# A change to a kernel

A Trainium2 kernel in Tile. Each change is traced through the code before it is run; then its result is given, and at the end why.

## The inputs

From the reference program:

~~~python
D_MODEL = 1024
BATCH = 1
SEQ = 1024
DEPTH = 1
CONV_WIDTH = D_MODEL
CONV_K = 3
N_Q_HEADS = 16
N_KV_HEADS = 4
HEAD_DIM = 64
ATTN_WIDTH = N_Q_HEADS * HEAD_DIM
KV_WIDTH = N_KV_HEADS * HEAD_DIM
WINDOW = 128
BLOCK = 128
N_BRANCHES = 2
EPS = 1e-6
NEG_INF = -1e30
IN_SIZES = (CONV_WIDTH, CONV_WIDTH, CONV_WIDTH, CONV_WIDTH,
            ATTN_WIDTH, KV_WIDTH, KV_WIDTH, ATTN_WIDTH,
            N_BRANCHES * D_MODEL)
IN_COLS = sum(IN_SIZES)
SPLIT_POINTS = tuple(int(c) for c in np.cumsum(IN_SIZES)[:-1])
N_MEM = 256
MIX_WIDTH = D_MODEL
POOL_WIDTH = MIX_WIDTH // 2
POOL_GROUPS = 4
POOL_GROUP_DIM = POOL_WIDTH // POOL_GROUPS
POOL_WINDOWS = (2, 4, 8, 16)
GLA_VALUE_WIDTH = MIX_WIDTH - POOL_WIDTH
GLA_KEY_WIDTH = GLA_VALUE_WIDTH // 2
GLA_HEADS = 4
GLA_DK = GLA_KEY_WIDTH // GLA_HEADS
GLA_DV = GLA_VALUE_WIDTH // GLA_HEADS
GLA_GATE_RANK = 16
GLA_GATE_NORMALIZER = 16.0
GLA_CHUNK = 64
OFF_Q = POOL_WIDTH
OFF_K = OFF_Q + GLA_KEY_WIDTH
XATTN_HEADS = 4
def setup_inputs(seed=0):
    out = dict(first_inputs(seed))
    for name, value in second_inputs(seed + 1).items():
        if name != "x":
            out[name + "_2"] = value
    return out
def setup_inputs(seed=0):
    import zlib
    import numpy as np
    out = dict(_drawn_inputs(seed))
    spreads = {}
    factors = {'q_norm_g': 8.0,
     'k_norm_g': 8.0,
     'sinks': 25.643,
     'gate_b': 8.0,
     'gk_b_2': 3.309,
     'gla_norm_w_2': 3.01,
     'norm_xattn_w_2': 8.0,
     'norm_mem_w_2': 7.201,
     'ffn_conv_b_2': 46.766,
     'norm_ffn_w_2': 8.0}
    for name, (base, spread) in spreads.items():
        noise = np.random.default_rng([zlib.crc32(name.encode()), seed]).standard_normal(out[name].shape)
        drawn = base * np.exp(spread * noise) if base else spread * noise
        out[name] = __import__('jax').numpy.asarray(drawn.astype(out[name].dtype))
    for name, factor in factors.items():
        out[name] = (out[name] * factor).astype(out[name].dtype)
    return out
~~~

## The kernel

This version passes the check below. Parts that the changes do not touch are left out, as marked.

~~~python
import numpy as np
from contextlib import ExitStack
import concourse.bass as bass
import concourse.tile as tile
from concourse import mybir
F32 = mybir.dt.float32
F32R = mybir.dt.float32r
U8 = mybir.dt.uint8
AF = mybir.ActivationFunctionType
ALU = mybir.AluOpType
AX = mybir.AxisListType
P = 128
D = 1024
NT = 1024
HT = 512
KT = 8
EPS = 1e-6
DFF = 2816
NFF = DFF // P
FF_GROUPS = ((0, 7), (7, 14), (14, 18), (18, 22))
POOL_WINDOWS = (2, 4, 8, 16)
VEC = {}
def _vec_layout():
    n = 0
    for name, w in (
        ("norm_g", 8), ("gate_b", 16), ("conv_w", 24), ("q_norm_g", 1), ("k_norm_g", 1),
        ("norm_mix", 8), ("pool_scale", 4), ("gk_b", 2), ("gla_norm", 1),
        ("norm_x", 8), ("norm_mem", 8), ("norm_ffn", 8),
        ("ffn_w", 132), ("ffn_b", 44), ("norm_fin", 8), ("sinks", 16),
    ):
        VEC[name] = n
        n += w
    VEC["_n"] = n
_vec_layout()
def _page_names():
# ... lines 36 to 45 left out
    names += [("wo", m) for m in range(KT)]
    names += [("glow",)]
    for p in range(2):
        names += [("q2", p), ("k2", p), ("v2", p, 0), ("v2", p, 1)]
    names += [("r2", i) for i in range(4)]
    names += [("p2", i) for i in range(4)]
# ... lines 52 to 61 left out
PAGES = _page_names()
PAGE = {n: i for i, n in enumerate(PAGES)}
def _stream():
    st = [("v", 0), ("v", 1)]
# ... lines 66 to 74 left out
    st += [("wo", m) for m in range(KT)] * 2
    st += [("glow",), ("p2", 0)]
    for p in range(2):
        st += [("q2", p), ("k2", p), ("v2", p, 0), ("v2", p, 1)]
    st += [("r2", 0), ("r2", 1), ("p2", 1), ("p2", 2), ("r2", 2), ("p2", 3), ("r2", 3)]
    st += [("wo2", m) for m in range(KT)] * 2
# ... lines 81 to 84 left out
    for g, (a, b) in enumerate(FF_GROUPS):
        for f in range(a, b):
            st += [("fg", f), ("fv", f)]
            if f == a and g in (1, 2):
                st += [("fd", g - 1, m) for m in range(KT)]
    st += [("fd", 2, m) for m in range(KT)]
    st += [("fd", 3, m) for m in range(KT)]
    return st
PAGE_COLS = {"glow": 128}
def build(tc, wp, vec, xT, memT, gk2, pw, cst, out, dbg=None):
    nc = tc.nc
    es = ExitStack()
    with es:
        _body(es, tc, nc, wp, vec, xT, memT, gk2, pw, cst, out, dbg)
def _body(es, tc, nc, wp, vec, xT, memT, gk2, pw, cst, out, dbg):
    cpool = es.enter_context(tc.tile_pool(name="cpool", bufs=1))
    wpool = es.enter_context(tc.tile_pool(name="wpool", bufs=2))
    hpool = es.enter_context(tc.tile_pool(name="hpool", bufs=64))
    gpool = es.enter_context(tc.tile_pool(name="gpool", bufs=8))
    tpool = es.enter_context(tc.tile_pool(name="tpool", bufs=8))
    spool = es.enter_context(tc.tile_pool(name="spool", bufs=4))
    psum = es.enter_context(tc.tile_pool(name="psum", bufs=1, space=bass.MemoryType.PSUM))
    es.enter_context(tc.manual_schedule())
    V, S, G, T = nc.vector, nc.scalar, nc.gpsimd, nc.tensor
    cnt = [0]
    def nm(s):
        cnt[0] += 1
        return f"{s}_{cnt[0]}"
    def hp(s, dt=F32, shape=(P, HT)):
        return hpool.tile(list(shape), dt, name=nm(s), tag="hp")
    def tp(s, dt=F32, shape=(P, HT)):
        return tpool.tile(list(shape), dt, name=nm(s), tag="tp")
    def pg(s, dt=F32, shape=(P, NT)):
        return gpool.tile(list(shape), dt, name=nm(s), tag="pg")
    def sm(s, shape, bufs=4):
        return spool.tile(list(shape), F32, name=nm(s), tag=s, bufs=bufs)
    def ps(tag, shape=(P, HT)):
        return psum.tile(list(shape), F32, name=nm("ps" + tag), tag=tag,
                         bufs={"mm": 3, "s": 2, "t": 2, "o": 1}[tag])
    def f(ap):
        return ap.bitcast(F32)
    def dump(name, ap):
        if dbg is not None and name in dbg:
            nc.sync.dma_start(dbg[name], ap)
    side = []
    def tick():
        W.flush()
        for g in list(side):
            if next(g, StopIteration) is StopIteration:
                side.remove(g)
    def drain():
        while side:
            tick()
    ident = cpool.tile([P, P], F32, name="ident")
    blk2 = cpool.tile([P, 2, 32], F32, name="blk2")
    mC = cpool.tile([P, P], F32, name="mC")
    ones = mC[:, 64:128]
    iC = cpool.tile([P, 2, P], U8, name="iC")
    rcnt = cpool.tile([P, 4, 16], F32, name="rcnt")
    vt = cpool.tile([P, VEC["_n"]], F32, name="vt")
    gkw = cpool.tile([16, 256], F32, name="gkw")
    nsink = cpool.tile([P, 16], F32, name="nsink")
    mhalf = cpool.tile([P, 8], F32, name="mhalf")
    def col(name, i=0, n=1):
        c = VEC[name] + i
        return vt[:, c:c + n]
    class Page:
        def __init__(self, his, los):
            self.his, self.los, self.n = his, los, 1024 // len(his)
        def __call__(self, c, n):
            i, c = c // self.n, c % self.n
            return self.his[i][:, c:c + n], self.los[i][:, c:c + n]
    class Weights:
        def __init__(self):
            self.names = _stream()
            self.raw, self.cut = {}, {}
            self.late = []
            self.nd = self.ns = self.ng = 0
        def dma(self):
            if self.nd < len(self.names):
                name = self.names[self.nd]
                n = ncols(name)
                raw = wpool.tile([P, 1024], F32, name=nm("wr"), tag="wr")
                nc.sync.dma_start(raw[:, :n], wp[PAGE[name], :, :n])
                self.raw[self.nd] = raw
                self.nd += 1
        def pf(self, spare=False):
            if self.ns < len(self.names):
                if self.ns >= self.nd:
                    self.dma()
                n = ncols(self.names[self.ns])
                raw = self.raw.pop(self.ns)
                if spare:
                    his = [hp("wsh", F32R) for _ in range(n // HT)]
                    los = [hp("wsl", F32R) for _ in range(n // HT)]
                    for i in range(n // HT):
                        c = slice(i * HT, (i + 1) * HT)
                        S.copy(his[i], raw[:, c])
                        self.late.append((los[i], raw[:, c], his[i]))
                else:
                    hi = wpool.tile([P, 1024], F32R, name=nm("wh"), tag="wh")
                    S.copy(hi[:, :n], raw[:, :n])
                    lo = wpool.tile([P, 1024], F32R, name=nm("wl"), tag="wl")
                    self.late.append((lo[:, :n], raw[:, :n], hi[:, :n]))
                    his, los = [hi], [lo]
                self.cut[self.ns] = Page(his, los)
                self.ns += 1
                while self.nd < min(self.ns + 2, len(self.names)):
                    self.dma()
        def flush(self):
            for lo, raw, hi in self.late:
                V.tensor_tensor(lo, raw, f(hi), ALU.subtract)
            self.late = []
        def get(self, name, pf=True, deep=False):
            assert self.names[self.ng] == name, (self.names[self.ng], name)
            if self.ns == self.ng:
                self.pf()
            self.flush()
            while pf and self.ns <= self.ng + (2 if deep else 1):
                self.pf(spare=deep and self.ns % 2 == 1)
            w = self.cut.pop(self.ng)
            self.ng += 1
            return w
    W = Weights()
    def ncols(name):
        if name[0] == "fd":
            a, b = FF_GROUPS[name[1]]
            return (b - a) * P
        return PAGE_COLS.get(name[0], 1024)
    def split(src, s, lo_in=None, eng=V):
        hi, lo = hp(s + "h", F32R), (lo_in or hp)(s + "l", F32R)
        S.copy(hi, src)
        eng.tensor_tensor(lo, src, f(hi), ALU.subtract)
        return hi, lo
    def mm3(out_ap, lh, ll, rh, rl, first, last):
        T.matmul(out_ap, lh, rh, start=first, stop=False)
        T.matmul(out_ap, lh, rl, start=False, stop=False)
        T.matmul(out_ap, ll, rh, start=False, stop=last)
    def dense(w, act, h, n=HT, msz=P, mid=None):
        o = ps("mm", (P, n))
        k = len(act)
        for kt in range(k):
            ah, al = act[kt][h]
            mm3(o[:msz], *w(kt * msz, msz), ah, al, kt == 0, kt == k - 1)
            if kt == k // 2 - 1:
                tick()
                if mid is not None:
                    mid()
        return o
    def both(name, act, evac):
        w = W.get(name)
        for h in range(2):
            evac(dense(w, act, h), h)
            tick()
    def first_two(na, nb, act, ea, eb):
        a = W.get(na)
        ea(dense(a, act, 0), 0)
        tick()
        b = W.get(nb, pf=False)
        eb(dense(b, act, 0), 0)
        tick()
# ... lines 246 to 251 left out
    def tokmajor(w, act, width, evac, halves=(0, 1)):
        for h in halves:
            for t2 in range(2):
                os_ = [ps("mm", (P, width)) for _ in range(2)]
                for half in range(2):
                    for i in range(2):
                        tk = slice((t2 * 2 + i) * P, (t2 * 2 + i + 1) * P)
                        for k in range(4):
                            kt = half * 4 + k
                            ah, al = act[kt][h]
                            mm3(os_[i], ah[:, tk], al[:, tk], *w[half](k * width, width), kt == 0, kt == KT - 1)
                        if half == 1:
                            evac(os_[i], h, t2 * 2 + i)
                    tick()
                    if half == 0 and t2 == 1 and h == 1:
                        W.pf()
    class Norm:
        def __init__(self):
            self.acc = None
        def add(self, x, eng=V):
            sq = tp("sq")[:, :x.shape[-1]]
            S.activation(sq, x, AF.Square)
            if self.acc is None:
                self.acc = sq
            else:
                eng.tensor_tensor(self.acc, self.acc, sq, ALU.add)
    def rstd_cols(sqs, nt, width, tag="t"):
        st = ps(tag, (P, 4, 64))
        for i, sq in enumerate(sqs):
            for t in range(nt):
                T.matmul(st[:, t, :], sq[:, t * P:(t + 1) * P], ones, start=i + t == 0, stop=i == len(sqs) - 1,
                         skip_group_check=True)
        ms = sm("ms", (P, 8))
        V.tensor_scalar(ms[:, :nt], st[:, :nt, 63], 1.0 / width, EPS, ALU.mult, ALU.add)
        rs = sm("rs", (P, 8))
        G.tensor_tensor(rs[:, :nt], ms[:, :nt], mhalf[:, :nt], ALU.pow)
        return rs
    def bcast_cols(rs, nt, tag="t"):
        R = ps(tag)
        for t in range(nt):
            T.matmul(R[:, t * P:(t + 1) * P], rs[:, t:t + 1].to_broadcast([P, P]), ident, start=True, stop=True)
        return R
    class Splits:
        def __init__(self, pool=False):
            self.due, self.n, self.pool = None, 0, pool
        def add(self, src, dst, s, lo_in=None):
            hi, lo = hp(s + "h", F32R), (lo_in or hp)(s + "l", F32R)
            S.copy(hi, src)
            dst[0], dst[1] = hi, lo
            self.flush()
            self.due = (lo, src, hi)
        def flush(self):
            if self.due is not None:
                lo, src, hi = self.due
                eng = G if self.pool and self.n % 2 else V
                eng.tensor_tensor(lo, src, f(hi), ALU.subtract)
                self.n += 1
                self.due = None
    def norm_thread(sqs, src, gname, h, nxt, fast, wait=1):
# ... lines 311 to 316 left out
        R = bcast_cols(rs, 4)
        sp = Splits(pool=fast)
        for kt in range(KT):
# ... lines 320 to 329 left out
    def grid(n):
        return [[None, None] for _ in range(n)]
    xs = grid(KT)
    def load_x(h, kt, eng=nc.sync):
        xs[kt][h] = hp("x")
        eng.dma_start(xs[kt][h], xT[kt, :, h * HT:(h + 1) * HT])
# ... lines 336 to 347 left out
    for kt in range(KT):
        load_x(1, kt)
    nc.gpsimd.dma_start(mC, cst[:, 128:256])
    nc.gpsimd.dma_start(ident, cst[:, 0:128])
    G.memset(mhalf, -0.5)
    G.memset(blk2, 0.0)
# ... lines 354 to 358 left out
    def raw_split(kt, h):
        x, g = xs[kt][h], col("norm_g", kt)
        hi, lo = hp("xrh", F32R), hp("xrl", F32R)
        S.activation(hi, x, AF.Copy, scale=g)
        V.scalar_tensor_tensor(lo, x, g, f(hi), ALU.mult, ALU.subtract)
        nrms[h].add(x, V if h and kt % 2 else G)
        hR[kt][h] = (hi, lo)
    def k_split(i):
        for p in range(2):
            wk[p].append(split(wkr[p, i], "wk"))
    def x_thread(h):
        rx[h] = rstd_cols([nrms[h].acc], 4, D, "o")
        for _ in range(3):
            yield
        R = bcast_cols(rx[h], 4, "s")
        yield
        sp = Splits(pool=True)
        for kt in range(KT):
            t = tp("xn")
            V.scalar_tensor_tensor(t, xs[kt][h], col("norm_g", kt), R, ALU.mult, ALU.mult)
            hT[kt][h] = [None, None]
            sp.add(t, hT[kt][h], "xn")
            if kt % 2:
                yield
        sp.flush()
    kp = [(pg("kh", F32R), pg("kl", F32R)) for _ in range(2)]
    wk = [[], []]
    def k_mm(o, p, kt, h):
        wh, wl = wk[p][kt // 4]
        c = slice(kt % 4 * P, kt % 4 * P + P)
        mm3(o, wh[:, c], wl[:, c], *hR[kt][h], kt == 0, kt == KT - 1)
    def k_dense(h):
        os_ = [ps("mm") for _ in range(2)]
        if h == 0:
            for kt in range(KT):
                for p in range(2):
                    k_mm(os_[p], p, kt, h)
            for p in range(2):
                k_evac(os_[p], p, h)
        else:
            for p in range(2):
                for kt in range(KT):
                    k_mm(os_[p], p, kt, h)
                    if kt == 3:
                        tick()
                k_evac(os_[p], p, h)
                tick()
    def k_evac(o, p, h):
        kh, kl = kp[p]
        sq = tp("ksq")
        S.activation(sq, o, AF.Square)
        kg = tp("kg")
        V.tensor_scalar(kg, o, col("k_norm_g"), None, ALU.mult)
        def thread():
            yield
            if p:
                yield
            st = ps("t", (P, 4, 64))
            for t in range(4):
                T.matmul(st[:, t, :], sq[:, t * P:(t + 1) * P], blk2.rearrange("p a b -> p (a b)"), start=True, stop=True)
            yield
            ms, r2 = sm("ms", (P, 8)), sm("r2", (P, 4))
            V.scalar_tensor_tensor(r2, rx[h][:, :4], 1.0 / 64, rx[h][:, :4], ALU.mult, ALU.mult)
            V.tensor_tensor(ms.rearrange("p (a b) -> p a b", b=2), st[:, :, 0:64:32],
                            r2[:, :, None].to_broadcast([P, 4, 2]), ALU.mult)
            V.tensor_scalar(ms, ms, EPS, None, ALU.add)
            rs = sm("rs", (P, 8))
            G.tensor_tensor(rs, ms, mhalf, ALU.pow)
            G.tensor_tensor(rs.rearrange("p (a b) -> p a b", b=2), rs.rearrange("p (a b) -> p a b", b=2),
                            rx[h][:, :4, None].to_broadcast([P, 4, 2]), ALU.mult)
            yield
            rb = tp("rb")
            V.tensor_copy(rb.rearrange("p (a b) -> p a b", b=64), rs[:, :, None].to_broadcast([P, 8, 64]))
            yield
            yield
            R = ps("t")
            for t in range(4):
                T.matmul(R[:, t * P:(t + 1) * P], rb[:, t * P:(t + 1) * P], ident, start=True, stop=True)
            yield
            V.tensor_tensor(kg, kg, R, ALU.mult)
            sl = slice(h * HT, (h + 1) * HT)
            S.copy(kh[:, sl], kg)
            V.tensor_tensor(kl[:, sl], kg, f(kh[:, sl]), ALU.subtract)
        side.insert(0, thread())
    vv = [(pg("vh", F32R, (P, 4, 256)), pg("vl", F32R, (P, 4, 256))) for _ in range(2)]
    def v_evac(o, h, t):
        vh, vl = vv[h]
        r = rx[h][:, t:t + 1]
        S.activation(vh[:, t, :], o, AF.Copy, scale=r)
        V.scalar_tensor_tensor(vl[:, t, :], o, r, f(vh[:, t, :]), ALU.mult, ALU.subtract)
    def second_half():
        for kt in range(KT):
            raw_split(kt, 1)
            if kt % 2:
                yield
        yield
        yield
        yield from x_thread(1)
    k_split(0)
    for kt in range(4):
        raw_split(kt, 0)
    k_split(1)
    for kt in range(4, KT):
        raw_split(kt, 0)
    wv = [W.get(("v", 0)), W.get(("v", 1), pf=False)]
    nc.gpsimd.dma_start(rcnt, cst[:, 386:450].rearrange("p (a b) -> p a b", a=4))
    iCf = tp("iCf", shape=(P, 2, P))
    nc.gpsimd.dma_start(iCf, cst[:, 450:706].rearrange("p (a b) -> p a b", a=2))
    nc.gpsimd.dma_start(gkw, gk2)
    k_dense(0)
    side.append(second_half())
    side.append(x_thread(0))
    tokmajor(wv, hR, 256, v_evac, (0,))
    k_dense(1)
    V.tensor_copy(iC, iCf)
    V.tensor_scalar(nsink, col("sinks", 0, 16), -1.0, None, ALU.mult)
    tokmajor(wv, hR, 256, v_evac, (1,))
    oT = [[[None, None] for _ in range(4)] for _ in range(2)]
    def z_evac(p, j):
        def run(o, h):
            t = hp("o")
            S.activation(t, o, AF.Silu)
            oT[p][j][h] = t
        return run
    for p in range(2):
        for j in range(4):
            if (p, j) == (0, 0):
                first_two(("z", 0, 0), ("z", 0, 1), hT, z_evac(0, 0), z_evac(0, 1))
            elif (p, j) != (0, 1):
                both(("z", p, j), hT, z_evac(p, j))
    qT = {}
    rqt = {}
    def q_group(p, h):
        rq = spool.tile([P, 4, 4, 2], F32, name=nm("rq"), tag="rq", bufs=3)
        rqt[p, h] = rq
        for j in range(4):
            w = W.get(("q", p, j), pf=False)
            o = dense(w, hT, h, mid=W.pf)
            tick()
            sq = tp("qsq")
            S.activation(sq, o, AF.Square)
            qh, ql = hp("qh", F32R), hp("ql", F32R)
            S.activation(qh, o, AF.Copy, scale=col("q_norm_g"))
            V.scalar_tensor_tensor(ql, o, col("q_norm_g"), f(qh), ALU.mult, ALU.subtract)
            qT[p, j, h] = (qh, ql)
            def stats(sq=sq, j=j):
                st = ps("t", (P, 4, 64))
                for t in range(4):
                    T.matmul(st[:, t, :], sq[:, t * P:(t + 1) * P], blk2.rearrange("p a b -> p (a b)"), start=True, stop=True)
                ms = sm("ms", (P, 8))
                V.tensor_scalar(ms.rearrange("p (a b) -> p a b", b=2), st[:, :, 0:64:32], 1.0, 64 * EPS, ALU.mult, ALU.add)
                G.tensor_tensor(rq[:, :, j, :], ms.rearrange("p (a b) -> p a b", b=2),
                                mhalf.rearrange("p (a b) -> p a b", b=2), ALU.pow)
                return
                yield
            side.append(stats())
    class Unit:
        def __init__(self, p, h, b, par):
            self.p, self.h, self.b, self.par = p, h, b, par
            self.n = 4 * h + b
            self.rows = slice(par * 64, par * 64 + 64)
            self.qc = slice(b * P, (b + 1) * P)
        def scores(self):
            p, n, h, par = self.p, self.n, self.h, self.par
            kh, kl = kp[p]
            rows, qc = self.rows, self.qc
            pr = tp("pr", shape=(P, 4, P))
            c0 = 0 if n else P
            kc = slice((n - 1) * P + c0, (n + 1) * P)
            if n == 0:
                G.memset(pr, -1e30)
            for half in range(2):
                s = ps("s", (P, 2, 256))
                for jj in range(2):
                    qh, ql = qT[p, half * 2 + jj, h]
                    mm3(s[:, jj, c0:], qh[rows, qc], ql[rows, qc], kh[rows, kc], kl[rows, kc], True, True)
                hs = slice(2 * half, 2 * half + 2)
                if n:
                    S.copy(pr[:, hs, :], s[:, :, 0:P])
                V.copy_predicated(pr[:, hs, :], iC[:, 0:1, :].to_broadcast([P, 2, P]), s[:, :, P:])
            rq = rqt[p, h]
            g = 2 * p + par
            mx = sm("mx", (P, 4))
            V.tensor_reduce(mx, pr, axis=AX.X, op=ALU.max, negate=True)
            V.tensor_tensor(mx, mx, rq[:, self.b, :, par], ALU.mult)
            nmx = sm("nmx", (P, 4))
            V.tensor_tensor(nmx, mx, nsink[:, g * 4:g * 4 + 4], ALU.min)
            sd = sm("sd", (P, 4))
            V.tensor_tensor(sd, nmx, col("sinks", g * 4, 4), ALU.add)
            self.pr, self.nmx, self.sd = pr, nmx, sd
        def expo(self):
            S.activation(self.sd, self.sd, AF.Exp)
            den = sm("den", (P, 4))
            rq = rqt[self.p, self.h]
            for j in range(4):
                S.activation(self.pr[:, j, :], self.pr[:, j, :], AF.Exp, bias=self.nmx[:, j:j + 1],
                             scale=rq[:, self.b, j, self.par:self.par + 1], accum_out=den[:, j:j + 1])
            self.den = den
        def finish(self):
            pr, den = self.pr, self.den
            V.tensor_tensor(den, den, self.sd, ALU.add)
            V.reciprocal(den, den)
            V.tensor_tensor(pr, pr, den[:, :, None].to_broadcast([P, 4, P]), ALU.mult)
        def turn(self):
            pt = ps("t", (P, 4, P))
            for j in range(4):
                T.transpose(pt[:, j, :], self.pr[:, j, :], ident)
            ch, cl = tp("pch", F32R, (P, 4, P)), tp("pcl", F32R, (P, 4, P))
            S.copy(ch, pt)
            V.tensor_tensor(cl, pt, f(ch), ALU.subtract)
            ops = []
            p, n = self.p, self.n
            vc = slice(p * P, (p + 1) * P)
            if n:
                ph, pl = tp("pph", F32R, (P, 4, P)), tp("ppl", F32R, (P, 4, P))
# ... lines 574 to 585 left out
        def values(self):
            o = ps("o")
            k = len(self.ops)
            for i, (a0, a1, b0, b1) in enumerate(self.ops):
                mm3(o, a0, a1, b0.rearrange("p a b -> p (a b)"), b1.rearrange("p a b -> p (a b)"), i == 0, i == k - 1)
            for j in range(4):
                t = oT[self.p][j][self.h]
                V.tensor_tensor(t[self.rows, self.qc], t[self.rows, self.qc], o[self.rows, j * P:(j + 1) * P], ALU.mult)
    osp = grid(KT)
    def attention():
# ... lines 596 to 599 left out
        for i in range(n + 3):
# ... lines 601 to 608 left out
            if i < n:
                units[i].scores()
            if i >= n - 6 and todo:
                j, h = todo.pop(0)
                osp[j][h] = split(oT[0][j][h], "o")
# ... lines 614 to 627 left out
    def gb_evac(m, fn):
        t = pg("mg")
        mg.append(t)
        def run(o, h):
            S.activation(t[:, h * HT:(h + 1) * HT], o, fn, bias=col("gate_b", 8 + m))
        return run
    for m in range(4):
# ... lines 635 to 638 left out
    def ao_evac(m):
        def run(o, h):
            sl = slice(h * HT, (h + 1) * HT)
            V.tensor_tensor(mg[m][:, sl], mg[m][:, sl], o, ALU.mult)
        return run
# ... lines 644 to 650 left out
    for c in range(KT):
        cs, accs, prev = [], [], []
        w0, w1, w2 = (col("conv_w", k * 8 + c) for k in range(3))
        def cc_evac(o, h):
            t = tp("cc")
            S.copy(t, o)
            cs.append(t)
        def cv_evac(o, h):
            cv = tp("cvp", shape=(P, HT + 2))
            if h == 0:
                G.memset(cv[:, 0:2], 0.0)
# ... lines 662 to 670 left out
        def cz_evac(o, h):
            t = tp("csz")
            S.activation(t, o, AF.Silu)
            V.tensor_tensor(accs[h], accs[h], t, ALU.mult)
        def cb_evac(o, h):
            V.tensor_tensor(accs[h], accs[h], o, ALU.mult)
            yc[c][h] = split(accs[h], "yc")
# ... lines 678 to 683 left out
    def mg_split(m, h):
        mgs[m][h] = split(mg[m][:, h * HT:(h + 1) * HT], "mg")
    def mg_thread(h, n):
        for m in range(n):
            mg_split(m, h)
            if m % 2:
                yield
    for m in range(KT):
        sg = []
        def ga_evac(o, h):
            t = tp("ga")
            S.activation(t, o, AF.Sigmoid, bias=col("gate_b", m))
            sg.append(t)
        def co_evac(o, h):
            sl = slice(h * HT, (h + 1) * HT)
            V.tensor_tensor(sg[h], sg[h], o, ALU.mult)
            V.tensor_tensor(mg[m][:, sl], mg[m][:, sl], sg[h], ALU.add)
            if m == KT - 1 and h == 0:
                mg_split(m, h)
        both(("ga", m), hT, ga_evac)
        if m == KT - 1:
            side.append(mg_thread(0, m))
            for h in range(2):
                for kt in range(KT):
                    load_x(h, kt, nc.gpsimd)
        both(("co", m), yc, co_evac)
    side.append(mg_thread(1, KT))
    dump("mg", mg[0])
    def residual(wname, act, gname, nxt, fast=True):
        for h in range(2):
            nrm = Norm()
            for m in range(KT):
                w = W.get((wname, m))
                o = dense(w, act, h)
                V.tensor_tensor(xs[m][h], xs[m][h], o, ALU.add)
                nrm.add(xs[m][h], V if m == KT - 1 else G)
                tick()
            side.append(norm_thread([nrm.acc], xs, gname, h, nxt, fast and h == 1, 1 + (h and not fast)))
    xn = grid(KT)
    residual("wo", mgs, "norm_mix", xn)
    gl = [None, None]
    def glow_evac(o, h):
        t = hp("gl")
        S.copy(t[:16], o[:16])
        gl[h] = t
    pwc = [None]
    cat = grid(KT)
    def p_evac(i):
        win = POOL_WINDOWS[i]
        ph_, pl_ = pg("poh", F32R), pg("pol", F32R)
        hist = []
        c = slice(i * P, (i + 1) * P)
        pr_ = sm("pwr", (P, P), 1)
        nc.gpsimd.dma_start(pr_, pw[:, c])
        ph = spool.tile([P, P], F32R, name=nm("pwh"), tag="pwh", bufs=1)
        S.copy(ph, pr_)
        pl = spool.tile([P, P], F32R, name=nm("pwl"), tag="pwl", bufs=1)
        V.tensor_tensor(pl, pr_, f(ph), ALU.subtract)
        def run(o, h):
            pt = tp("pt", shape=(P, HT + 16))
            if h == 0:
                G.memset(pt[:, 0:16], 0.0)
            else:
                V.tensor_copy(pt[:, 0:16], hist[0][:, HT:HT + 16])
            S.copy(pt[:, 16:], o)
            hist.append(pt)
            src, d = pt, 1
            while d < win:
                nx = tp("pw", shape=(P, HT + 16))
                V.tensor_tensor(nx[:, 2 * d - 1:], src[:, 2 * d - 1:], src[:, d - 1:HT + 16 - d], ALU.add)
                src, d = nx, 2 * d
            s = tp("pd")
            V.scalar_tensor_tensor(s, src[:, 16:], 1.0 / win, pt[:, 16:], ALU.mult, ALU.subtract)
            if h == 0:
                t16 = sm("t16", (P, 16), 1)
                V.tensor_tensor(t16[:, :win], src[:, 16:16 + win], rcnt[:, i, :win], ALU.mult)
                V.tensor_tensor(s[:, :win], t16[:, :win], pt[:, 16:16 + win], ALU.subtract)
            hi, lo = tp("pdh", F32R), tp("pdl", F32R)
            S.copy(hi, s)
            V.tensor_tensor(lo, s, f(hi), ALU.subtract)
            def mix():
                for _ in range(3):
                    yield
                o = ps("t")
                mm3(o, ph, pl, hi, lo, True, True)
                sl = slice(h * HT, (h + 1) * HT)
                S.activation(ph_[:, sl], o, AF.Copy, scale=col("pool_scale", i))
                V.scalar_tensor_tensor(pl_[:, sl], o, col("pool_scale", i), f(ph_[:, sl]), ALU.mult, ALU.subtract)
                cat[i][h] = (ph_[:, sl], pl_[:, sl])
            side.append(mix())
        return run
    def glow_dense(a, h):
        o = ps("mm")
        for kt in range(KT):
            ah, al = xn[kt][h]
            mm3(o[:16], *a(kt * 16, 16), ah, al, kt == 0, kt == KT - 1)
            if kt == 3:
                tick()
        return o
    gates = {}
    def gate_chain(p, h, wait=1):
        for _ in range(wait):
            yield
        z = ps("t")
        T.matmul(z, gkw[:, p * P:(p + 1) * P], gl[h][:16], start=True, stop=True)
        a, b = tp("ga"), tp("gb")
        S.activation(a, z, AF.Abs, bias=col("gk_b", p))
        V.tensor_scalar(b, z, col("gk_b", p), 0.0, ALU.add, ALU.min)
        yield
        S.activation(a, a, AF.Exp, scale=-1.0)
        S.activation(a, a, AF.Ln, bias=1.0)
        yield
        V.tensor_tensor(b, b, a, ALU.subtract)
        for c in range(8):
            cs_ = slice(c * 64, (c + 1) * 64)
            V.tensor_tensor_scan(a[:, cs_], b[:, cs_], b[:, cs_], 0.0, ALU.add, ALU.bypass)
        e1, e2, e3 = hp("e1"), hp("e2"), hp("e3")
        g3 = a.rearrange("p (c t) -> p c t", t=64)
        V.tensor_tensor(e3.rearrange("p (c t) -> p c t", t=64), g3[:, :, 63:64].to_broadcast([P, 8, 64]), g3,
                        ALU.subtract)
        yield
        S.activation(e1, a, AF.Exp, scale=1.0 / 16)
        S.activation(e2, a, AF.Exp, scale=-1.0 / 16)
        dc = sm("dc", (P, 8), 4)
        S.activation(dc, g3[:, :, 63], AF.Exp, scale=1.0 / 16)
        S.activation(e3, e3, AF.Exp, scale=1.0 / 16)
        gates[p, h] = (e1, e2, e3, dc)
    a = W.get(("glow",))
    glow_evac(glow_dense(a, 0), 0)
    side.append(gate_chain(0, 0))
    tick()
    b = W.get(("p2", 0), pf=False)
    pe = p_evac(0)
    pe(dense(b, xn, 0), 0)
    tick()
    o = glow_dense(a, 1)
    W.pf()
    glow_evac(o, 1)
    side.append(gate_chain(0, 1, 2))
    tick()
    pe(dense(b, xn, 1), 1)
    tick()
    v2 = {}
    gla = grid(4)
    def gla_project(p, first=False):
        def q_evac(o, h):
            e1 = gates[p, h][0]
            V.scalar_tensor_tensor(e1, o, 0.125, e1, ALU.mult, ALU.mult)
        def k_evac2(o, h):
            e2, e3 = gates[p, h][1:3]
            V.tensor_tensor(e3, o, e3, ALU.mult)
            V.tensor_tensor(e2, o, e2, ALU.mult)
            def turn():
                yield
                tt = ps("t", (P, 4, P))
                for t in range(4):
                    T.transpose(tt[:, t, :], e3[:, t * P:(t + 1) * P], ident)
                S.copy(e3.rearrange("p (a b) -> p a b", a=4), tt)
            side.append(turn())
        both(("q2", p), xn, q_evac)
        both(("k2", p), xn, k_evac2)
        if first:
            side.append(gate_chain(1, 0))
            side.append(gate_chain(1, 1, 2))
        v2[p] = [pg("v2", shape=(P, 4, 256)) for _ in range(2)]
        def v_evac2(o, h, t):
            S.copy(v2[p][h][:, t, :], o)
        tokmajor([W.get(("v2", p, 0)), W.get(("v2", p, 1), pf=False)], xn, 256, v_evac2)
    def gla_thread(p):
        st = [pg("st", shape=(P, 8, P)) for _ in range(2)]
        G.memset(st[0][:, 0, :], 0.0)
        for c in range(15):
            h, t, r0 = c // 8, (c % 8) // 2, (c % 2) * 64
            o = ps("s", (P, 256))
            T.matmul(o, gates[p, h][2][r0:r0 + 64, t * P:(t + 1) * P], v2[p][h][r0:r0 + 64, t, :], start=True, stop=True)
            h1, c1 = (c + 1) // 8, (c + 1) % 8
            dc = gates[p, h][3]
            for a in range(2):
                rw = slice(a * 64, a * 64 + 64)
                V.scalar_tensor_tensor(st[h1][rw, c1, :], st[h][rw, c % 8, :], dc[rw, c % 8:c % 8 + 1],
                                       o[rw, a * P:(a + 1) * P], ALU.mult, ALU.add)
            if c % 2:
                yield
        def unit(h, a):
            rw = slice(a * 64, a * 64 + 64)
            qd, kd = gates[p, h][:2]
            s = ps("t", (P, 4, P))
            for t in range(4):
                tk = slice(t * P, (t + 1) * P)
                T.matmul(s[:, t, :], kd[rw, tk], qd[rw, tk], start=True, stop=True)
            sc = tp("sc", shape=(P, 4, P))
            G.memset(sc, 0.0)
            V.copy_predicated(sc, iC[:, 1:2, :].to_broadcast([P, 4, P]), s)
            yield
            o = ps("o")
            for t in range(4):
                T.matmul(o[:, t * P:(t + 1) * P], v2[p][h][:, t, a * P:(a + 1) * P], sc[:, t, :], start=True, stop=False,
                         skip_group_check=True)
                for cc in range(2):
                    c = 2 * t + cc
                    if h == 0 and c == 0:
                        continue
                    T.matmul(o[:, c * 64:(c + 1) * 64], st[h][rw, c, :], qd[rw, c * 64:(c + 1) * 64],
                             start=False, stop=cc == 1, skip_group_check=True)
            sq = tp("osq")
            S.activation(sq, o, AF.Square)
            og = hp("og")
            V.tensor_scalar(og, o, col("gla_norm"), None, ALU.mult)
            yield
            rs = rstd_cols([sq], 4, P)
            yield
            yield
            R = bcast_cols(rs, 4)
            V.tensor_tensor(og, og, R, ALU.mult)
            gla[2 * p + a][h] = og
        live = []
        for h in range(2):
            for a in range(2):
                live.append(unit(h, a))
                for g in list(live):
                    if next(g, StopIteration) is StopIteration:
                        live.remove(g)
                yield
        while live:
            for g in list(live):
                if next(g, StopIteration) is StopIteration:
                    live.remove(g)
            yield
    def r_evac(i):
        def run(o, h):
            t = tp("sr")
            S.activation(t, o, AF.Silu)
            V.tensor_tensor(gla[i][h], gla[i][h], t, ALU.mult)
            cat[4 + i][h] = split(gla[i][h], "gla", tp if i == 3 else None)
        return run
    gla_project(0, True)
    side.append(gla_thread(0))
    gla_project(1)
    drain()
    side.append(gla_thread(1))
    both(("r2", 0), xn, r_evac(0))
    both(("r2", 1), xn, r_evac(1))
    both(("p2", 1), xn, p_evac(1))
    drain()
    both(("p2", 2), xn, p_evac(2))
    both(("r2", 2), xn, r_evac(2))
    both(("p2", 3), xn, p_evac(3))
    both(("r2", 3), xn, r_evac(3))
    drain()
    dump("gla", gla[0][0])
    order = [4, 5, 6, 7, 0, 1, 2, 3]
    act = [cat[i] for i in order]
    mem = []
    def mem_thread():
        ml = []
        for i in range(4):
            t = tp("mem", shape=(P, 2, 256))
            nc.gpsimd.dma_start(t, memT[2 * i:2 * i + 2].rearrange("k p t -> p k t"))
            ml.append(t)
        yield
        yield
        st = ps("t", (P, 4, 64))
        for i in range(4):
            sq = tp("msq", shape=(P, 2, 256))
            S.activation(sq, ml[i], AF.Square)
            yield
            for k in range(2):
                for t in range(2):
                    T.matmul(st[:, t, :], sq[:, k, t * P:(t + 1) * P], ones, start=i + k + t == 0, stop=i == 3 and k == 1,
                             skip_group_check=True)
        ms = sm("ms", (P, 8))
        V.tensor_scalar(ms[:, :2], st[:, :2, 63], 1.0 / D, EPS, ALU.mult, ALU.add)
# ... lines 956 to 958 left out
        R = bcast_cols(rs, 2)
        for i in range(4):
            for k in range(2):
                V.scalar_tensor_tensor(ml[i][:, k, :], ml[i][:, k, :], col("norm_mem", 2 * i + k), R[:, :256],
                                       ALU.mult, ALU.mult)
            hi, lo = split(ml[i].rearrange("p a b -> p (a b)"), "mem")
            for k in range(2):
                c = slice(k * 256, (k + 1) * 256)
                mem.append([(hi[:, c], lo[:, c])])
            yield
    xn = grid(KT)
    side.append(mem_thread())
    residual("wo2", act, "norm_x", xn, False)
    km = []
    kmt = [(pg("kmh", F32R, (P, 4, 256)), pg("kml", F32R, (P, 4, 256))) for _ in range(2)]
    for m in range(KT):
        w = W.get(("mk", m), deep=True)
        o = dense(w, mem, 0, 256)
        kh, kl = kmt[m // 4]
        S.copy(kh[:, m % 4, :], o)
        V.tensor_tensor(kl[:, m % 4, :], o, f(kh[:, m % 4, :]), ALU.subtract)
        km.append((kh[:, m % 4, :], kl[:, m % 4, :]))
        tick()
    vm = [(pg("vmh", F32R), pg("vml", F32R)) for _ in range(2)]
    for c in range(2):
        os_ = [ps("s" if c else "mm") for _ in range(2)]
        for i in range(4):
            w = W.get(("mv", c, i), deep=4 * c + i < 6)
            for k in range(2):
                kt = 2 * i + k
                ah, al = mem[kt][0]
                for t in range(2):
                    tk = slice(t * P, (t + 1) * P)
                    mm3(os_[t], ah[:, tk], al[:, tk], *w(k * HT, HT), kt == 0, kt == KT - 1)
            tick()
        for t in range(2):
            sl = slice(c * HT, (c + 1) * HT)
            S.copy(vm[t][0][:, sl], os_[t])
            V.tensor_tensor(vm[t][1][:, sl], os_[t], f(vm[t][0][:, sl]), ALU.subtract)
    drain()
    ox = grid(KT)
    def xattn(h, q):
        def soft(hd, t2):
            s = ps("s", (P, 2, 256))
            for tt in range(2):
                tk = slice((2 * t2 + tt) * P, (2 * t2 + tt + 1) * P)
                for k in range(2):
                    qh, ql = q[2 * hd + k]
                    kh, kl = km[2 * hd + k]
                    mm3(s[:, tt, :], qh[:, tk], ql[:, tk], kh, kl, k == 0, k == 1)
            mx = sm("mx", (P, 4))
            V.tensor_reduce(mx[:, :2], s, axis=AX.X, op=ALU.max)
            nmx = sm("nmx", (P, 4))
            V.tensor_scalar(nmx[:, :2], mx[:, :2], -1.0 / 16, None, ALU.mult)
            pr = tp("xp", shape=(P, 2, 256))
            den = sm("den", (P, 4))
            for tt in range(2):
# ... lines 1016 to 1018 left out
        def norm(pr, den):
            V.reciprocal(den[:, :2], den[:, :2])
            V.tensor_tensor(pr, pr, den[:, :2, None].to_broadcast([P, 2, 256]), ALU.mult)
        def turn(pr, t2, pth, ptl):
            pt = ps("t", (P, 2, 2, P))
            for tt in range(2):
                for mt in range(2):
                    T.transpose(pt[:, mt, tt, :], pr[:, tt, mt * P:(mt + 1) * P], ident)
            for mt in range(2):
                c = slice(t2 * 256, (t2 + 1) * 256)
                src = pt[:, mt].rearrange("p a b -> p (a b)")
                S.copy(pth[mt][:, c], src)
                V.tensor_tensor(ptl[mt][:, c], src, f(pth[mt][:, c]), ALU.subtract)
        def values(hd, pth, ptl):
            for k in range(2):
                o = ps("s" if k else "o")
                dc = slice((2 * hd + k) * P, (2 * hd + k + 1) * P)
                for mt in range(2):
                    mm3(o, vm[mt][0][:, dc], vm[mt][1][:, dc], pth[mt], ptl[mt], mt == 0, mt == 1)
                oh, ol = hp("oxh", F32R), hp("oxl", F32R)
                S.copy(oh, o)
                V.tensor_tensor(ol, o, f(oh), ALU.subtract)
                ox[2 * hd + k][h] = (oh, ol)
# ... lines 1042 to 1055 left out
    def xq(h):
        q = []
        for m in range(KT):
            w = W.get(("xq", m))
            o = dense(w, xn, h)
            qh, ql = hp("xqh", F32R), hp("xql", F32R)
            S.copy(qh, o)
            V.tensor_tensor(ql, o, f(qh), ALU.subtract)
            q.append((qh, ql))
            tick()
        return q
# ... lines 1067 to 1105 left out
    def down(g, halves, norms=None):
        act = [acts[ft][1:] for ft in range(*FF_GROUPS[g])]
        for m in range(KT):
            w = W.get(("fd", g, m))
            for h in halves:
                o = dense(w, act, h)
                V.tensor_tensor(xs[m][h], xs[m][h], o, ALU.add)
                if norms is not None:
                    norms.add(xs[m][h])
                tick()
# ... lines 1116 to 1125 left out
    def final(sqs, h, c, n, last):
# ... lines 1127 to 1133 left out
        R = bcast_cols(rs, n // P)
# ... lines 1135 to 1165 left out
def _layout(inp):
    A = lambda n: np.ascontiguousarray(np.asarray(inp[n]))
    w = {}
    def tiles(W, n):
        K = W.shape[0]
        return W[:, n * P:(n + 1) * P].reshape(K // P, P, P).transpose(1, 0, 2).reshape(P, -1)
    w_in = A("w_in")[0]
    c0 = 0
# ... lines 1174 to 1190 left out
    def put(name, a):
        pages[PAGE[name], :, :a.shape[1]] = a
    def rows(W, k0, nk):
        return W[k0 * P:(k0 + nk) * P].reshape(nk, P, -1).transpose(1, 0, 2).reshape(P, -1)
# ... lines 1195 to 1242 left out
    def cols(a):
        return np.asarray(a).reshape(-1, P).T
    vec = np.concatenate([
        cols(A("norm_g")), cols(A("gate_b")), cols(A("conv_w")),
        np.tile(A("q_norm_g")[0], 2)[:, None], np.tile(A("k_norm_g")[0], 2)[:, None],
# ... lines 1248 to 1270 left out
def kernel(**inputs):
# ... lines 1272 to 1277 left out
    for name, a in _layout(inputs).items():
        arrays[f"in_{name}_dram"] = a
        args.append(nc.dram_tensor(f"in_{name}_dram", a.shape, _mybir.dt.from_np(a.dtype), kind="ExternalInput").ap())
    args.append(nc.dram_tensor("out_0_dram", (KT, P, NT), F32, kind="ExternalOutput").ap())
# ... lines 1282 to 1287 left out
~~~

## The check

Each version is built for the chip and then run in the instruction-level simulator with its race detector on. The run must end, and the outputs must be finite and agree with the reference within bounds. A version can fail by a data race, a semaphore race, a deadlock, NaN or inf, wrong values, a read of memory that it has not written, or a refusal by the build. The simulator fills memory that was never written with NaN and refuses most reads of bytes that still belong to an earlier tile. Tile gives a tile its slot at its first write; tiles of one tag take their slots in the order in which the code first writes them, while other ready work may be reordered; a deadlock over slots is found when the kernel is built.

## Change 1, to the kernel above

~~~diff
--- before.py
+++ after.py
@@ -142,7 +142,7 @@
     iC = cpool.tile([P, 2, P], U8, name="iC")
     rcnt = cpool.tile([P, 4, 16], F32, name="rcnt")
     vt = cpool.tile([P, VEC["_n"]], F32, name="vt")
-    gkw = cpool.tile([16, 256], F32, name="gkw")
+    gkw = cpool.tile([32, 256], F32, name="gkw")
     nsink = cpool.tile([P, 16], F32, name="nsink")
     mhalf = cpool.tile([P, 8], F32, name="mhalf")
     def col(name, i=0, n=1):
@@ -464,7 +464,8 @@
     nc.gpsimd.dma_start(rcnt, cst[:, 386:450].rearrange("p (a b) -> p a b", a=4))
     iCf = tp("iCf", shape=(P, 2, P))
     nc.gpsimd.dma_start(iCf, cst[:, 450:706].rearrange("p (a b) -> p a b", a=2))
-    nc.gpsimd.dma_start(gkw, gk2)
+    for i in range(2):
+        nc.gpsimd.dma_start(gkw[16 * i:16 * i + 16], gk2)
     k_dense(0)
     side.append(second_half())
     side.append(x_thread(0))
@@ -724,7 +725,7 @@
     gl = [None, None]
     def glow_evac(o, h):
         t = hp("gl")
-        S.copy(t[:16], o[:16])
+        S.copy(t[:32], o[:32])
         gl[h] = t
     pwc = [None]
     cat = grid(KT)
@@ -772,11 +773,20 @@
                 cat[i][h] = (ph_[:, sl], pl_[:, sl])
             side.append(mix())
         return run
-    def glow_dense(a, h):
+    gw = [None]
+    def glow_weights():
+        w = W.get(("glow",))
+        t = tp("gw", F32R, (P, KT, 32))
+        hi, lo = (x.rearrange("p (k c) -> p k c", c=16) for x in w(0, KT * 16))
+        S.copy(t[:, :, 0:16], f(hi))
+        V.tensor_copy(t[:, :, 16:32], f(lo))
+        gw[0] = t
+    def glow_dense(h):
         o = ps("mm")
         for kt in range(KT):
             ah, al = xn[kt][h]
-            mm3(o[:16], *a(kt * 16, 16), ah, al, kt == 0, kt == KT - 1)
+            T.matmul(o[:32], gw[0][:, kt, :], ah, start=kt == 0, stop=False, skip_group_check=True)
+            T.matmul(o[:16], gw[0][:, kt, 0:16], al, start=False, stop=kt == KT - 1, skip_group_check=True)
             if kt == 3:
                 tick()
         return o
@@ -785,7 +795,7 @@
         for _ in range(wait):
             yield
         z = ps("t")
-        T.matmul(z, gkw[:, p * P:(p + 1) * P], gl[h][:16], start=True, stop=True)
+        T.matmul(z, gkw[:, p * P:(p + 1) * P], gl[h][:32], start=True, stop=True)
         a, b = tp("ga"), tp("gb")
         S.activation(a, z, AF.Abs, bias=col("gk_b", p))
         V.tensor_scalar(b, z, col("gk_b", p), 0.0, ALU.add, ALU.min)
@@ -808,15 +818,15 @@
         S.activation(dc, g3[:, :, 63], AF.Exp, scale=1.0 / 16)
         S.activation(e3, e3, AF.Exp, scale=1.0 / 16)
         gates[p, h] = (e1, e2, e3, dc)
-    a = W.get(("glow",))
-    glow_evac(glow_dense(a, 0), 0)
+    glow_weights()
+    glow_evac(glow_dense(0), 0)
     side.append(gate_chain(0, 0))
     tick()
     b = W.get(("p2", 0), pf=False)
     pe = p_evac(0)
     pe(dense(b, xn, 0), 0)
     tick()
-    o = glow_dense(a, 1)
+    o = glow_dense(1)
     W.pf()
     glow_evac(o, 1)
     side.append(gate_chain(0, 1, 2))
@@ -864,38 +874,51 @@
                                        o[rw, a * P:(a + 1) * P], ALU.mult, ALU.add)
             if c % 2:
                 yield
-        def unit(h, a):
-            rw = slice(a * 64, a * 64 + 64)
+        def unit(h, b):
             qd, kd = gates[p, h][:2]
-            s = ps("t", (P, 4, P))
-            for t in range(4):
-                tk = slice(t * P, (t + 1) * P)
-                T.matmul(s[:, t, :], kd[rw, tk], qd[rw, tk], start=True, stop=True)
-            sc = tp("sc", shape=(P, 4, P))
+            c0 = 4 * b
+            qz = tp("qz", shape=(P, 4, 2, 64))
+            G.memset(qz, 0.0)
+            for a in range(2):
+                rw = slice(a * 64, a * 64 + 64)
+                G.tensor_copy(qz[rw, :, a, :], qd[rw, b * 256:(b + 1) * 256].rearrange("p (c t) -> p c t", t=64))
+            s = ps("t", (P, 2, 2, P))
+            for a in range(2):
+                rw = slice(a * 64, a * 64 + 64)
+                for t in range(2):
+                    tk = slice((2 * b + t) * P, (2 * b + t + 1) * P)
+                    T.matmul(s[:, a, t, :], kd[rw, tk], qd[rw, tk], start=True, stop=True)
+            sc = tp("sc", shape=(P, 2, 2, P))
             G.memset(sc, 0.0)
-            V.copy_predicated(sc, iC[:, 1:2, :].to_broadcast([P, 4, P]), s)
-            yield
-            o = ps("o")
-            for t in range(4):
-                T.matmul(o[:, t * P:(t + 1) * P], v2[p][h][:, t, a * P:(a + 1) * P], sc[:, t, :], start=True, stop=False,
-                         skip_group_check=True)
+            V.copy_predicated(sc.rearrange("p a b c -> p (a b) c"), iC[:, 1:2, :].to_broadcast([P, 4, P]),
+                              s.rearrange("p a b c -> p (a b) c"))
+            yield
+            o = ps("o", (P, 2, 256))
+            for t in range(2):
+                for a in range(2):
+                    T.matmul(o[:, a, t * P:(t + 1) * P], v2[p][h][:, 2 * b + t, a * P:(a + 1) * P], sc[:, a, t, :],
+                             start=a == 0, stop=False, skip_group_check=True)
                 for cc in range(2):
                     c = 2 * t + cc
-                    if h == 0 and c == 0:
+                    if h == 0 and c0 + c == 0:
                         continue
-                    T.matmul(o[:, c * 64:(c + 1) * 64], st[h][rw, c, :], qd[rw, c * 64:(c + 1) * 64],
+                    T.matmul(o[:, :, c * 64:(c + 1) * 64], st[h][:, c0 + c, :], qz[:, c].rearrange("p a t -> p (a t)"),
                              start=False, stop=cc == 1, skip_group_check=True)
             sq = tp("osq")
-            S.activation(sq, o, AF.Square)
-            og = hp("og")
-            V.tensor_scalar(og, o, col("gla_norm"), None, ALU.mult)
+            S.activation(sq, o.rearrange("p a t -> p (a t)"), AF.Square)
+            og = []
+            for a in range(2):
+                if b == 0:
+                    gla[2 * p + a][h] = hp("gla")
+                og.append(gla[2 * p + a][h][:, b * 256:(b + 1) * 256])
+                V.tensor_scalar(og[a], o[:, a], col("gla_norm"), None, ALU.mult)
             yield
             rs = rstd_cols([sq], 4, P)
             yield
             yield
             R = bcast_cols(rs, 4)
-            V.tensor_tensor(og, og, R, ALU.mult)
-            gla[2 * p + a][h] = og
+            for a in range(2):
+                V.tensor_tensor(og[a], og[a], R[:, a * 256:(a + 1) * 256], ALU.mult)
         live = []
         for h in range(2):
             for a in range(2):
~~~

### Trace

1. The hunks, in order.
- `gkw` grows from [16,256] to [32,256] in `cpool`.
- Two gpsimd DMAs load `gk2` into `gkw[0:16]` and `gkw[16:32]`.
- `glow_evac` copies 32 partitions of the "mm" PSUM tile instead of 16.
- New `glow_weights` builds a "tp" tile `gw` [P,8,32] F32R holding hi and lo. `glow_dense` issues two matmuls per kt, into `o[:32]` and `o[:16]`.
- The `gate_chain` matmul contracts over 32 rows.
- The call sites use `glow_weights()` and `glow_dense(h)`.
- `unit(h, b)` now covers both heads for half of the tokens. It adds a "tp" tile `qz`, reshapes `s` ("t" bank) to [P,2,2,P] and `o` ("o" bank) to [P,2,256], changes the `start` flags, and writes `og` as slices of `hp("gla")`.

2. `gkw`. The DMAs write partitions 0..15 and 16..31, disjoint, both from the same [16,256] source. All 32 rows read by `gkw[:, p * P:(p + 1) * P]` are written. Tile orders the matmul after both loads.

3. Glow arithmetic. `w(0, 128)` gives hi and lo of [P,128]. `W.get` runs `self.flush()` for this page before returning, so lo has its writer. Column `kt*16+c` lands in `t[:, kt, c]` (hi) and `t[:, kt, 16+c]` (lo). All 256 elements per partition are written.
Per kt: rows 0..15 receive wh·ah + wh·al and rows 16..31 receive wl·ah. Only kt=0's first matmul has `start`; it clears quadrant 0 and writes all 32 rows and 512 columns. The later ones add. The gate matmul forms gk·(rows 0..15) + gk·(rows 16..31), the old three-term sum. `S.copy(t[:32], o[:32])` reads only written rows. Values are kept.

4. "tp" slots (8). Does `gw` block a slot it depends on? Its last reader is `glow_dense(1)`. Tp tiles first written in between: the remaining `norm_thread` tiles for h=1 (partly left out, so the count cannot be formed), `ga`, `gb` of `gate_chain(0,0)`, and in `pe(..., 0)` with win=2: `pt`, one `pw`, `pd`, `pdh`, `pdl`. Long holders are `gw`, `pt` (kept in `hist` until h=1), `pdh`/`pdl` (until `mix`, three ticks), `ga`/`gb`. That is six of eight, leaving two to rotate. No deadlock can be shown from the printed lines; it stays a possibility. In `unit`, `qz` and `sc` live one yield, `sq` one more; with staggered units about five are live beside `sr` or the pool tiles.

5. `qz`. `G.memset(qz, 0.0)` covers the whole tile, then `qz[rw, :, a, :]` takes head a's queries on rows a*64..a*64+63. GpSimd touches SBUF only, and each copy keeps its partitions. The state matmul `st[h][:, c0 + c, :]` (K=128) against `qz[:, c]` gives 128 columns (a,t); the zeros select the right head. Is every `st` row written? `st[0][:, 0, :]` by memset, chunks 1..15 by the loop for both `rw`. Yes. The output pattern `o[:, :, c*64:(c+1)*64]` is [P,2,64] in (a,t) order, matching the moving columns.

6. Score matmuls into `s`, one PSUM tile of 2048 bytes per partition, one bank, all 128 partitions. Order issued:
- a=0, t=0 and t=1: `kd[0:64]`, `qd[0:64]`, row tile at 0.
- a=1, t=0 and t=1: `kd[64:128]`, `qd[64:128]`, row tile at 64.
In the passing version each unit's `s` saw a single `rw`. Now the second and third matmuls are neighbours on TensorE, from different row tiles, into the same bank and the same quadrants. What orders them? No data dependency: the columns are disjoint (128..255 against 256..383). Two TensorE instructions under Tile get queue order only. The Trainium skill, "TensorE: Matmul & The Clock Gate", states that matmuls in distinct row groups run concurrently, starting a few ns apart. The Trainium skill, "PSUM — Partial Sum Buffer", states that different row tiles may not access one bank at the same time, that software must synchronise them, and that such writes raise the collision error. No line puts a wait between them. This is a PSUM bank conflict, met in `unit(0, 0)` of `gla_thread(0)`.

7. Is the same pattern in the passing state loop? `T.matmul(o, gates[p, h][2][r0:r0 + 64, ...` alternates r0 0 and 64, but each trip takes a fresh `ps("s", ...)` tile, so the two row tiles go to different banks or wait on a release. It gives no cover for step 6. The flags on `s` are all start and stop with nothing accumulating, so they are harmless in themselves.

8. Accumulation in `o`, bank columns a*256 + t*128. Trip t=0 with b=1:
- a=0, `start=True`: clears the bank's bits, writes 0..127.
- a=1, `start=False`: columns 256..383, bits clear, overwrites.
- c=0, 1: columns 0..127 and 256..383, bits set, add.
Trip t=1:
- a=0, `start=True`: clears the bits again, data of t=0 stays and is finished; writes 128..255.
- a=1: 384..511, bits clear, overwrites.
- c=2, 3 add onto set bits.
For h=0, b=0 the c=0 matmul is skipped, which matches the zero state. All these matmuls are K=128, one row tile. The Trainium skill, "PSUM — Partial Sum Buffer", names this idiom as valid with disjoint columns. The sums are right.

9. Mask and norm. `sc` flattened as (a t) has four blocks of P, each masked by `iC[:, 1:2, :]`, same as before. `sq` columns are a*256+token; `rstd_cols([sq], 4, P)` gives four blocks, `bcast_cols` returns R in the same column order, and `R[:, a*256:(a+1)*256]` meets `og[a]`. The loop passes its `a` as `b`, so b=0 runs its second stage first and creates `hp("gla")`; b=1 writes columns 256..511 one round later.

10. Does `r_evac` read `gla` too early? `drain()` precedes r2 0 and 1 for p=0, and another `drain()` precedes r2 2 and 3 for p=1. Both halves are traced by then. The hp count is four tiles per p, as before, taken slightly earlier.

11. Weighing. Values, written-bits and initialisation all close (steps 3, 5, 8, 9). A tp deadlock is possible but not shown. The one fault standing is step 6: `T.matmul(s[:, a, t, :], kd[rw, tk], qd[rw, tk], ...)` writes one bank from row tiles 0 and 64 back to back with only queue order, in every unit on every schedule. The forecast is a PSUM bank conflict reported as a data race.

Verdict before the run: it fails with a data race (chance of passing: 17 in 100).

### Result

The version failed with a data race.

~~~text
PsumBankConflict: PSUM bank conflict (core 0): PE WRITE(pst_1581_9561) and the earlier PE WRITE(pst_1581_9561) both use PSUM bank 5, partitions 0-31, and nothing orders them: the earlier instruction is PE instruction #5835 and engine PE is only synchronized with PE instructions through #5815. PSUM collision: two Tensor Engine matmuls from different row tiles (stationary operands at SBUF partitions 0 and 64, tiling mode 64x128) write the same PSUM bank quadrant (partitions 0-127 and 0-127) without ordering. The PE array runs different row tiles of one tiling mode concurrently; on trn2 this is NRT error 1004 (PSUM_COLLISION) at 4 or more fp32 columns per matmul and silently wrong sums at 1-2 columns.
Prior Instruction I-9563 :  PE Matmult out=[dt.float32@pst_1581_9561_set+128:[[512, 128], [1, 128]]] in=[dt.float32@e1_1487_8867_set+128:[[512, 64], [1, 128]], dt.float32@e2_1488_8868_set+128:[[512, 64], [1, 128]]] start_tensor_calc=True stop_tensor_calc=True tile_size=(64, 128) tile_position=(0, 0) 
Current Instruction I-9564 :  PE Matmult out=[dt.float32@pst_1581_9561_set+256:[[512, 128], [1, 128]]] in=[dt.float32@e1_1487_8867_set+32768:[[512, 64], [1, 128]], dt.float32@e2_1488_8868_set+32768:[[512, 64], [1, 128]]] start_tensor_calc=True stop_tensor_calc=True tile_size=(64, 128) tile_position=(64, 0) 
~~~

## Trying a fix

Step 6 found this. The prior I-9563 is a=0, t=1, at +128 from `e1` and `e2`, tile position (0, 0); the current I-9564 is a=1, t=0, at +256, position (64, 0). Both write bank 5 through `s`. The repair must give `s` one row tile; `qz`, already zero-padded, does so without another PSUM slot.

~~~diff
--- before.py
+++ after.py
@@ -884,9 +884,9 @@
                 G.tensor_copy(qz[rw, :, a, :], qd[rw, b * 256:(b + 1) * 256].rearrange("p (c t) -> p c t", t=64))
             s = ps("t", (P, 2, 2, P))
-            for a in range(2):
-                rw = slice(a * 64, a * 64 + 64)
-                for t in range(2):
-                    tk = slice((2 * b + t) * P, (2 * b + t + 1) * P)
-                    T.matmul(s[:, a, t, :], kd[rw, tk], qd[rw, tk], start=True, stop=True)
+            for t in range(2):
+                tk = slice((2 * b + t) * P, (2 * b + t + 1) * P)
+                for cc in range(2):
+                    T.matmul(s[:, :, t, cc * 64:(cc + 1) * 64], kd[:, tk],
+                             qz[:, 2 * t + cc].rearrange("p a t -> p (a t)"), start=True, stop=True)
             sc = tp("sc", shape=(P, 2, 2, P))
             G.memset(sc, 0.0)
~~~

All four matmuls now contract over 128 rows, so `s` has one row tile. Each fills 64 columns in both head blocks, together all 512, and the zeros in `qz` remove the other head's products. No slot is added. The remaining risks are the two-run output pattern under the group check, and the Pool memset and copies of `qz`, whose second copy starts at partition 64 and relies on Tile's ordering. A pass is the likelier outcome. Chance of passing: 82 in 100.

The patched version passed the check.

The pass confirms that `s` no longer meets the bank conflict and that its values hold; the patched version was not run on a chip. It cures the fault, giving up the overlap of the two heads' score matmuls, which now wait for the Pool fills of `qz`. "The repair must give `s` one row tile" is too strong: one bank per head would also do. The printed code shows no other place to mend.

## Why change 1 failed

The rule comes from the message and from the skill page on PSUM cited in step 6, which agree: different row tiles of one tiling mode must not write one bank quadrant without synchronisation. In the passing kernel `rw` was fixed per unit, so each `s` saw one row tile.

The fault would be expected on a chip too (not run): each matmul writes 128 fp32 columns, above the 4 at which both sources give error 1004.

The trace in hindsight. Step 6 decided it, naming the very pair of matmuls reported. The operand offsets confirm b=0; `unit(0, 0)` of `gla_thread(0)` is likely, as the message names neither p nor h.

Step 4 rested on the partly left-out `norm_thread` and left a "tp" deadlock open; the version was built and ran, so no slot deadlock exists. The patched version keeps the `gkw` loads, `glow_dense`, `qz` and the `start=a == 0` flags unchanged, so steps 2, 3, 5 and 8 hold in the simulator.

To carry over. When a change merges matmuls on different partition slices (such as rows 0..63 and 64..127) into one PSUM tile, check whether two row tiles now write the same bank and quadrants with only queue order between them; disjoint columns do not separate them.
